# A change to a kernel

A Trainium2 kernel in Tile for eight cores. Each change is traced through the code before it is run; then its result is given, and at the end why.

## The inputs

From the reference program:

~~~python
D_MODEL = 1024
BATCH = 1
SEQ = 256
DEPTH = 2
CHUNK = 64
Q_BLOCK = 128
EPS = 1e-6
A_HEADS = 4
A_DK = 64
A_DV = 2 * A_DK
B_HEADS = 4
B_DH = 64
IDX_HEADS = 8
IDX_DIM = 32
DSA_TOPK_MAX = 256
C_HEADS = 4
C_Q_LORA = 256
C_KV_LORA = 128
C_NOPE = 32
C_ROPE = 16
C_DV = 64
ROPE_THETA = 10000.0
REL_BUCKETS = 32
REL_MAX_DIST = 128
N_GROUPS = 4
EXPERTS_PER_GROUP = 8
N_EXPERTS = N_GROUPS * EXPERTS_PER_GROUP
TOP_K_IN_GROUP = 2
D_EXPERT = 512
MOE_BLOCK = 256
IN_SPLITS = (A_HEADS * 2 * A_DK, A_HEADS * 2 * A_DK, A_HEADS * A_DV,
             B_HEADS * B_DH, B_HEADS * B_DH, B_HEADS * B_DH,
             IDX_HEADS * IDX_DIM, IDX_DIM, IDX_HEADS,
             C_Q_LORA, C_KV_LORA, C_ROPE)
D_IN = sum(IN_SPLITS)
D_MIX = A_HEADS * A_DV + B_HEADS * B_DH + C_HEADS * C_DV
kernel_name = "hymba_style_diff_dsa_mla_hiermoe"
_drawn_inputs = setup_float32
def setup_float32(seed: int = 0) -> dict:
    key = jax.random.key(0)
    ks = jax.random.split(key, 24)
    f32 = jnp.float32
    def nrm(k, shape, scale):
        return jax.random.normal(k, shape, f32) * scale
    def gain(k, shape):
        return 1.0 + 0.02 * jax.random.normal(k, shape, f32)
    return {
        "x": nrm(ks[0], (BATCH, SEQ, D_MODEL), 1.0),
        "w_in": nrm(ks[1], (DEPTH, D_MODEL, D_IN), D_MODEL ** -0.5),
        "w_out": nrm(ks[2], (DEPTH, D_MIX, D_MODEL), D_MIX ** -0.5),
        "norm_mix": gain(ks[3], (DEPTH, D_MODEL)),
        "norm_ffn": gain(ks[4], (DEPTH, D_MODEL)),
        "rel_bias": nrm(ks[5], (REL_BUCKETS, A_HEADS + B_HEADS), 0.5),
        "lam_q1": nrm(ks[6], (DEPTH, A_DK), 0.1),
        "lam_k1": nrm(ks[7], (DEPTH, A_DK), 0.1),
        "lam_q2": nrm(ks[8], (DEPTH, A_DK), 0.1),
        "lam_k2": nrm(ks[9], (DEPTH, A_DK), 0.1),
        "diff_subln": gain(ks[10], (DEPTH, A_DV)),
        "mla_q_norm": gain(ks[11], (DEPTH, C_Q_LORA)),
        "mla_kv_norm": gain(ks[12], (DEPTH, C_KV_LORA)),
        "w_uq": nrm(ks[13], (DEPTH, C_Q_LORA, C_HEADS * (C_NOPE + C_ROPE)), C_Q_LORA ** -0.5),
        "w_ukv": nrm(ks[14], (DEPTH, C_KV_LORA, C_HEADS * (C_NOPE + C_DV)), C_KV_LORA ** -0.5),
        "w_group": nrm(ks[15], (DEPTH, D_MODEL, N_GROUPS), D_MODEL ** -0.5),
        "b_group": nrm(ks[16], (DEPTH, N_GROUPS), 0.01),
        "w_expert": nrm(ks[17], (DEPTH, D_MODEL, N_EXPERTS), D_MODEL ** -0.5),
        "b_expert": nrm(ks[18], (DEPTH, N_EXPERTS), 0.01),
        "w_gate": nrm(ks[19], (DEPTH, N_EXPERTS, D_MODEL, D_EXPERT), D_MODEL ** -0.5),
        "w_up": nrm(ks[20], (DEPTH, N_EXPERTS, D_MODEL, D_EXPERT), D_MODEL ** -0.5),
        "w_down": nrm(ks[21], (DEPTH, N_EXPERTS, D_EXPERT, D_MODEL), D_EXPERT ** -0.5),
        "norm_final": gain(ks[22], (D_MODEL,)),
    }
def setup_float32(seed=0):
    import zlib
    import numpy as np
    out = dict(_drawn_inputs(seed))
    spreads = {}
    factors = {'mla_q_norm': 4.51,
     'mla_kv_norm': 3.78,
     'b_group': 4.081,
     'b_expert': 3.679,
     'norm_final': 8.009,
     'lam_q2': 4.663}
    for name, (base, spread) in spreads.items():
        noise = np.random.default_rng([zlib.crc32(name.encode()), seed]).standard_normal(out[name].shape)
        drawn = base * np.exp(spread * noise) if base else spread * noise
        out[name] = __import__('jax').numpy.asarray(drawn.astype(out[name].dtype))
    for name, factor in factors.items():
        out[name] = (out[name] * factor).astype(out[name].dtype)
    return out
def setup_inputs():
    return {k: jnp.asarray(v).astype(jnp.bfloat16) for k, v in setup_float32(0).items()}
~~~

## The kernel

This version passes the check below. Parts that the changes do not touch are left out, as marked.

~~~python
import math
import numpy as np
import ml_dtypes
from concourse import mybir
import concourse.bass as bass
import concourse.tile as tile
BF = mybir.dt.bfloat16
F32 = mybir.dt.float32
HF = mybir.dt.float16
I32 = mybir.dt.int32
Op = mybir.AluOpType
AF = mybir.ActivationFunctionType
AX = mybir.AxisListType
GROUPS = [list(range(8))]
NEG = -1.0e30
EPS = 1e-6
RING = 14
def input_shard_spec():
    ax = ("core_a", "core_b", "hbm")
    return {
        "w_gate": (None, ax, None, None),
        "w_up": (None, ax, None, None),
        "w_down": (None, ax, None, None),
    }
def _bucket(rel):
    half, exact = 16, 8
    ret = np.where(rel > 0, half, 0)
    n = np.abs(rel)
    nf = np.maximum(n, 1).astype(np.float32)
    large = exact + (
        np.log(nf / np.float32(exact)).astype(np.float32) / np.float32(math.log(128 / exact)) * np.float32(half - exact)
    ).astype(np.int32)
    large = np.minimum(large, half - 1)
    return ret + np.where(n < exact, n, large)
# ... lines 35 to 67 left out
def kernel(tc, ins, outs):
# ... lines 69 to 73 left out
    pid = nc.sync.partition_id()
    half, hd = pid % 2, pid // 2
# ... lines 76 to 78 left out
    with contextlib.ExitStack() as st:
        cst = st.enter_context(tc.sbuf_pool(name="cst", bufs=1))
        wp = st.enter_context(tc.sbuf_pool(name="wp", bufs=1))
        ring = st.enter_context(tc.sbuf_pool(name="ring", bufs=RING))
        wk = st.enter_context(tc.sbuf_pool(name="wk", bufs=1))
        w2 = st.enter_context(tc.sbuf_pool(name="w2", bufs=1))
        psp = st.enter_context(tc.psum_pool(name="psp", bufs=8))
        dr = st.enter_context(tc.tile_pool(name="dr", bufs=1, space=bass.MemoryType.DRAM))
        def bank(shape=(128, 512), dt=F32):
            return psp.tile(list(shape), dt, name="bank", tag="bank")
        def warm(n, behind=None):
            w = bank()
            if behind is not None:
                nc.tensor.matmul(w[0:32, 0:32], lhsT=onesf[0:32, 0:32], rhs=behind, start=True, stop=True)
            for _ in range(n):
                nc.tensor.matmul(w[:, :], lhsT=cb[:, 0:128], rhs=cb[:, 0:512], start=True, stop=True)
        dep = mybir.DependencyInfo(mybir.DependencyClass.Sync, mybir.DependencyReason.DATA)
        chain = []
        last = {}
        holds = []
        def after(inst, prev):
            if prev is not None:
                tc.add_manual_dep(inst.ins, prev.ins.name, dep, reason="pool order")
            return inst
        def chained(out, in_, us=1.6):
            d = nc.sync.dma_start(out=out, in_=in_)
            fly = 0.0
            for i in range(len(chain) - 1, -1, -1):
                fly += chain[i][1]
                if fly >= 4.4:
                    tc.add_manual_dep(d.ins, chain[i][0].ins.name, dep, reason="pace")
                    break
            for h in holds:
                tc.add_manual_dep(d.ins, h[0].ins.name, dep, reason="behind the exchange")
                h[1] -= us
            while holds and holds[0][1] <= 0:
                holds.pop(0)
            chain.append((d, us))
        def hold(inst):
            holds.append([inst, 4.5])
        ET = mybir.EngineType
        st.enter_context(tc.manual_schedule(engines={ET.PE, ET.Activation, ET.DVE}))
        def plain(o, i, us=0.0):
            return nc.sync.dma_start(out=o, in_=i)
        x = ins["x"]
        xt = wk.tile([128, 2, 1024], BF, name="xt", tag="bigx")
        for j in range(2):
            plain(xt[:, j, :], x[0][128 * j : 128 * j + 128, :])
        cf = cst.tile([128, packed.shape[1]], F32, name="cf")
        nc.scalar.dma_start(out=cf[:], in_=dconst[:, :])
        cb = cf[:].bitcast(BF)
        C = {k: cb[:, o : o + n] for k, (o, n) in coff.items()}
        ident = C["ident"]
        ropek = cf[:, packed.shape[1] - 64 :].rearrange("p (j f) -> p j f", j=2)
        gbf = cst.tile([128, 5, 8], BF, name="gbf")
        nc.scalar.dma_start(out=gbf[:, 0:2, :], in_=ins["norm_mix"][:, :].rearrange("l (p k) -> p l k", k=8))
        gst = cst.tile([8, 128], BF, name="gst")
# ... lines 136 to 139 left out
        mhalf = cst.tile([128, 4], F32, name="mhalf")
        nc.gpsimd.memset(mhalf[:], -0.5)
        wexpt = cst.tile([128, 1], F32, name="wexpt")
        nc.scalar.activation(wexpt[:], mhalf[:, 0:1], AF.Exp)
        wz, wqk, wob, wuq, wukv, wr_b = {}, {}, {}, {}, {}, {}
        def attn_loads(l):
            wv = ins["w_in"][l].rearrange("(p k) f -> p k f", k=8)
            wz[l] = wp.tile([128, 8, 888], BF, name="wz", tag="wz")
            wqk[l] = wp.tile([128, 8, 384], BF, name="wqk", tag="wqk")
            wuq[l] = wp.tile([128, 2, 48], BF, name="wuq", tag="wuq")
            wukv[l] = wp.tile([128, 96], BF, name="wukv", tag="wukv")
            return [
                (wz[l][:, :, 0:296], wv[:, :, 2304:2600], 1.84),
                (wz[l][:, :, 296:696], wv[:, :, 2600:3000], 2.48),
                (wz[l][:, :, 696:824], wv[:, :, bass.ds(hd * 128 + 1024, 128)], 1.46),
                (wqk[l][:, :, 128:256], wv[:, :, bass.ds(hd * 128 + 512, 128)], 1.46),
                (wqk[l][:, :, 0:128], wv[:, :, bass.ds(hd * 128, 128)], 1.46),
                (wuq[l][:], ins["w_uq"][l].rearrange("(k p) f -> p k f", p=128)[:, :, bass.ds(hd * 48, 48)], 0.14),
                (wukv[l][:], ins["w_ukv"][l][:, bass.ds(hd * 96, 96)], 0.14),
                (wqk[l][:, :, 320:384], wv[:, :, bass.ds(hd * 64 + 1792, 64)], 0.73),
                (wqk[l][:, :, 256:320], wv[:, :, bass.ds(hd * 64 + 1536, 64)], 0.73),
                (wz[l][:, :, 824:888], wv[:, :, bass.ds(hd * 64 + 2048, 64)], 0.73),
            ]
        def load_out_weights(l):
            wob[l] = wp.tile([128, 2, 1024], BF, name="wob", tag="wob")
            chained(wob[l][:, 0, :], ins["w_out"][l][bass.ds(hd * 128, 128), :], 0.8)
            chained(wob[l][0:64, 1, :], ins["w_out"][l][bass.ds(hd * 64 + 512, 64), :], 0.4)
            chained(wob[l][64:128, 1, :], ins["w_out"][l][bass.ds(hd * 64 + 768, 64), :], 0.4)
            wr_b[l] = (wp.tile([128, 32], BF, name="wrg", tag="wrg"), wp.tile([128, 256], BF, name="wre", tag="wre"))
            chained(wr_b[l][0][:], ins["w_group"][l].rearrange("(p k) f -> p (k f)", k=8), 0.1)
            chained(wr_b[l][1][:], ins["w_expert"][l].rearrange("(p k) f -> p (k f)", k=8), 0.1)
        tab = cst.tile([32, 2], BF, name="tab")
        hc = cst.tile([128, 160], F32, name="hc")
        hot = cst.tile([32, 256], F32, name="hot")
        def load_tables():
            with nc.allow_non_contiguous_dma("tiny table columns"):
                plain(tab[:].unsqueeze(2), ins["rel_bias"][:, :].rearrange("b (g h) -> b g h", g=2)[:, :, bass.ds(hd, 1)])
            plain(hot[:], dhot[bass.ds(half, 1), :, :].rearrange("o p f -> (o p) f"))
            plain(hc[:], dhalf[bass.ds(half, 1), :, :].rearrange("o p f -> (o p) f"))
        loads0 = attn_loads(0)
        chained(*loads0[0])
        load_tables()
        for ld_ in loads0[1:]:
            chained(*ld_)
        maskt = hc[:, 0:128].bitcast(BF)
        oht = hot[:].bitcast(BF)
        ropeq = hc[:, 128:160]
        lamt = wk.tile([2, 4, 64], BF, name="lamt", tag="hh")
        rbias = cst.tile([32, 2, 40], BF, name="rbias")
        wik4, wkr, wuqg, wukvg = {}, {}, {}, {}
        identh = cst.tile([128, 128], HF, name="identh")
        gTm = cst.tile([128, 16], F32, name="gTm")
        g_mix = [gTm[:, 8 * l : 8 * l + 8] for l in range(2)]
        hT = wk.tile([128, 256, 8], HF, name="hT", tag="hT")
        junk = wk.tile([128, 2, 1024], BF, name="junk", tag="ypart")
        gT = cst.tile([128, 32], F32, name="gT")
        nc.vector.tensor_copy(gTm[:].rearrange("p (a k) -> p a k", k=8), gbf[:, 0:2, :])
        warm(5)
        ssx = [wk.tile([128, 1], F32, name=f"ssx{j}") for j in range(2)]
        rx = [wk.tile([128, 1], F32, name=f"rx{j}") for j in range(2)]
        rx2 = [wk.tile([128, 1], F32, name=f"rx2{j}") for j in range(2)]
        dgx = [wk.tile([128, 128], HF, name=f"dgx{j}") for j in range(2)]
# ... lines 202 to 208 left out
        wik4[0] = wk.tile([128, 8, 4, 32], BF, name="wik4", tag="xsel")
        nc.scalar.copy(wik4[0][:], wz[0][:, :, 256:288].unsqueeze(2).to_broadcast([128, 8, 4, 32]))
        nc.vector.tensor_scalar(dgx[0][:], identh[:], rx2[0][:], 0.0, Op.mult, Op.add)
        tpx = {}
        def xtrans(j, q4):
            tp = tpx[j, q4] = bank((128, 4, 128))
            for k in range(4):
                nc.tensor.matmul(tp[:, k, :], lhsT=xt[:, j, 4 * q4 + k :: 8], rhs=dgx[j][:], start=True, stop=True)
        def xevac(j, q4):
            nd = 4 if q4 == 0 else 2
            ks = slice(4 * q4, 4 * q4 + nd)
            nc.vector.tensor_tensor(
                hT[:, 128 * j : 128 * j + 128, ks].rearrange("p t k -> p k t"),
                tpx[j, q4][:, 0:nd, :],
                g_mix[0][:, ks].unsqueeze(2).to_broadcast([128, nd, 128]),
                Op.mult,
            )
            for k in range(nd, 4):
                kk = 4 * q4 + k
                nc.scalar.activation(hT[:, 128 * j : 128 * j + 128, kk], tpx[j, q4][:, k, :], AF.Identity, scale=g_mix[0][:, kk : kk + 1])
# ... lines 229 to 233 left out
        for i, n in enumerate(("lam_q1", "lam_k1", "lam_q2", "lam_k2")):
            after(nc.gpsimd.dma_start(out=lamt[:, i, :], in_=ins[n][:, :]), rxi)
        bp = bank((2, 512))
        nc.tensor.matmul(bp[:, :], lhsT=tab[:], rhs=oht, start=True, stop=True)
        bvt = cst.tile([2, 512], BF, name="bvt")
        nc.scalar.copy(bvt[:], bp[:, :])
        scr = dr.tile([2, 512], BF, name="scr")
        scri = after(nc.gpsimd.dma_start(out=scr[:, :], in_=bvt[:]), rxi)
# ... lines 242 to 249 left out
        iota1f = cst.tile([128, 32], F32, name="iota1f")
        onesf = cst.tile([128, 128], F32, name="onesf")
        iota32 = cst.tile([32, 32], F32, name="iota32")
        identf = cst.tile([128, 128], F32, name="identf")
        nc.gpsimd.memset(onesf[:], 1.0)
        oneh = cst.tile([128, 1], HF, name="oneh")
        nc.gpsimd.memset(oneh[:], 1.0)
        epst = cst.tile([128, 1], F32, name="epst")
        nc.gpsimd.memset(epst[:], EPS)
        lam_init = [0.8 - 0.6 * math.exp(-0.3 * l) for l in range(2)]
        nlam = cst.tile([128, 2], F32, name="nlam")
        lamb = cst.tile([128, 2], F32, name="lamb")
        for l in range(2):
            nc.gpsimd.memset(lamb[:, l : l + 1], -lam_init[l])
        g_sub = cst.tile([128, 2], F32, name="g_sub")
        rbf = cst.tile([32, 2, 40], F32, name="rbf")
        qsc = 48.0 ** -0.5
        xT = wk.tile([128, 8, 32], F32, name="xT0")
# ... lines 268 to 271 left out
        def late_loads(behind):
            for sl, n in ((slice(0, 4), "b_group"), (slice(8, 40), "b_expert")):
                after(nc.gpsimd.dma_start(out=rbias[:, :, sl], in_=ins[n][:, :].partition_broadcast(32)), behind)
        def later_constants():
            after(nc.gpsimd.tensor_copy(iota1f[:], C["iota1"]), last["rope"])
            after(nc.gpsimd.tensor_scalar(iota32[:], C["iota1"][0:32, :], -1.0, 0.0, Op.add, Op.add), last["rope"])
            after(nc.gpsimd.tensor_copy(identf[:], ident), last["rope"])
            for l in range(2):
                after(nc.gpsimd.tensor_scalar(g_sub[:, l : l + 1], gT[:, 24 + l : 25 + l], 1.0 - lam_init[l], 0.0, Op.mult, Op.add), last["rope"])
        lam_t = {}
        def lambdas0():
            lp = wk.tile([2, 2, 64], F32, name="lp", tag="xgf")
            ls = cst.tile([2, 2], F32, name="ls")
            for i in range(2):
                nc.vector.scalar_tensor_tensor(lp[:, i, :], lamt[:, 2 * i, :], 1.0, lamt[:, 2 * i + 1, :], Op.mult, Op.mult, accum_out=ls[:, i : i + 1])
            le = cst.tile([2, 2], F32, name="le")
            nc.scalar.activation(le[:], ls[:], AF.Exp)
            lam_t["le"] = le
        def lambdas1():
            le = lam_t["le"]
            ld = cst.tile([2, 2], F32, name="ld")
            nc.vector.scalar_tensor_tensor(ld[:], C["ident"][0:2, 0:2], le[:, 1:2], C["ident"][0:2, 0:2], Op.mult, Op.mult)
            ld2 = cst.tile([2, 2], F32, name="ld2")
            nc.vector.scalar_tensor_tensor(ld2[:], C["ident"][0:2, 0:2], le[:, 0:1], ld[:], Op.mult, Op.subtract)
            lam_t["ld2"] = ld2
        def lambdas2():
            pla = bank((128, 2))
            nc.tensor.matmul(pla[:, :], lhsT=onesf[0:2, :], rhs=lam_t["ld2"][:], start=True, stop=True)
            for l in range(2):
                nc.scalar.activation(nlam[:, l : l + 1], pla[:, l : l + 1], AF.Identity, scale=-1.0, bias=lamb[:, l : l + 1])
        def residual():
            nc.gpsimd.memset(rbias[:, :, 4:8], -3.0e38)
            after(nc.gpsimd.tensor_copy(rbf[:], rbias[:]), last["an"])
            tpo = bank((128, 8, 32), BF)
            for k in range(8):
                nc.tensor.transpose(tpo[:, k, :], xo[:, k::8], ident[0:32, 0:32])
            nc.scalar.copy(xT[:], tpo[:])
        xo = wk.tile([32, 1024], BF, name="xo", tag="xrow")
        plain(xo[:], x[0][bass.ds(pid * 32, 32), :])
        biasT = cst.tile([128, 2, 256], BF, name="biasT")
        biasA = cst.tile([128, 256], BF, name="biasA")
        wexp = {}
        pieces = ([], [])
        def load_expert(l, kind, e):
            t = ring.tile([128, 4096], BF, name="we", tag="we")
# ... lines 317 to 326 left out
            else:
                src = ins[kind][l, e].rearrange("(p k) f -> p (k f)", k=8)
                w = 2048 // n
                for i in range(2 * n):
                    pieces[0].append((t[:, w * i : w * i + w], src[:, w * i : w * i + w], 1.6 / n))
        def expert_loads(l, which):
            pieces[0].clear()
            pieces[1].clear()
            for k, e in which:
                load_expert(l, k, e)
            return pieces[0] + pieces[1]
        order = [(k, e) for k in ("w_gate", "w_up") for e in range(4)]
        down = [("w_down", e) for e in range(4)]
        def load_bias(prev):
            for i in range(2):
                v = scr[i, 16:272]
                v = bass.AP(v.tensor, v.offset, [[32, 8], [1, 16], [1, 256]])
                after(nc.gpsimd.dma_start(out=biasT[:, i, :], in_=v), prev)
        for p in expert_loads(0, order[:2]):
            chained(*p)
        load_out_weights(0)
        for p in expert_loads(0, order[2:]) + expert_loads(0, down):
            chained(*p)
        def softmax_rows(ps, pname):
            nm = w2.tile([128, 1], F32, name=pname + "nm")
            nc.vector.tensor_reduce(nm[:], ps, AX.X, Op.max, negate=True)
            pe = w2.tile([128, 256], HF, name=pname + "pe")
            sm = w2.tile([128, 1], F32, name=pname + "sm")
            nc.scalar.activation(pe[:], ps, AF.Exp, bias=nm[:], accum_out=sm[:])
            rs = w2.tile([128, 1], F32, name=pname + "rs")
            nc.vector.reciprocal(rs[:], sm[:])
            return pe, rs
        def transpose_p(src, name):
            tps = bank((128, 2, 128), HF)
            for j in range(2):
                nc.tensor.transpose(tps[:, j, :], src[:, 128 * j : 128 * j + 128], identh[:])
            o = w2.tile([128, 2, 128], HF, name=name)
            return tps, o
        def prep_index(l):
            wik4[l] = wk.tile([128, 8, 4, 32], BF, name="wik4", tag="xsel")
            nc.scalar.copy(wik4[l][:], wz[l][:, :, 256:288].unsqueeze(2).to_broadcast([128, 8, 4, 32]))
        def prep_rope(l, prev=None):
            wkr[l] = wk.tile([128, 8, 32], BF, name="wkr", tag="wkr")
            after(nc.gpsimd.tensor_copy(wkr[l][:, :, 0:16], wz[l][:, :, 680:696]), prev)
            after(nc.gpsimd.tensor_copy(wkr[l][:, :, 16:24], wz[l][:, :, 688:696]), prev)
            return after(nc.gpsimd.tensor_copy(wkr[l][:, :, 24:32], wz[l][:, :, 680:688]), prev)
        def prep_latent(l, prev=None):
            wuqg[l] = wk.tile([128, 2, 64], HF, name="wuqg", tag="wuqg")
            for f in range(2):
                after(nc.gpsimd.tensor_scalar(wuqg[l][:, f, 0:48], wuq[l][:, f, :], g_q[l][:, f : f + 1], qsc, Op.mult, Op.mult), prev)
            after(nc.gpsimd.tensor_copy(wuqg[l][:, :, 48:56], wuqg[l][:, :, 40:48]), prev)
            nc.gpsimd.tensor_copy(wuqg[l][:, :, 56:64], wuqg[l][:, :, 32:40])
            wukvg[l] = wk.tile([128, 96], HF, name="wukvg", tag="wukvg")
            last[l] = after(nc.gpsimd.tensor_scalar(wukvg[l][:], wukv[l][:], g_kv[l], 0.0, Op.mult, Op.add), prev)
        def attention(l, hT):
            hk = [hT[:, :, k] for k in range(8)]
            hq = wk.tile([128, 8, 8, 16], HF, name="hq", tag="th")
# ... lines 384 to 391 left out
            ikT = wk.tile([128, 256], HF, name="ikT", tag="ikT")
# ... lines 393 to 396 left out
            iw = wk.tile([128, 8], F32, name="iw", tag="iw")
# ... lines 398 to 402 left out
            iqT = wk.tile([128, 2, 128], HF, name="iqT", tag="iqT")
            nc.vector.tensor_copy(iqT[:], ps_iq[:])
            dg = wk.tile([128, 4, 128], HF, name="dg", tag="ysl")
# ... lines 406 to 415 left out
            rl = wk.tile([128, 4, 2, 256], HF, name="rl", tag="yq")
# ... lines 417 to 428 left out
            cT = wk.tile([128, 4, 128], HF, name="cT", tag="cT")
            nc.scalar.copy(cT[:].rearrange("p a b -> p (a b)"), ps_c[:, :])
            csq = wk.tile([128, 4, 128], HF, name="csq", tag="hTm")
# ... lines 432 to 446 left out
            ps_k = bank((128, 256))
            for k in range(8):
                nc.tensor.matmul(ps_k[:, :], lhsT=wqk[l][:, k, 128:256], rhs=hk[k], start=k == 0, stop=k == 7)
            kAT = wk.tile([128, 256], HF, name="kAT", tag="kAT")
            nc.scalar.copy(kAT[:], ps_k[:])
            sc = [wk.tile([128, 256], F32, name=f"sc{i}", tag=f"sc{i}") for i in range(2)]
            m8 = wk.tile([128, 8, 8], F32, name="m8", tag="m8")
            state = [psc[:, :], 0]
            def rounds(n):
                for _ in range(n):
                    cur, r = state
                    nc.vector.max(m8[:, r, :], cur)
                    nc.vector.match_replace(sc[r % 2][:], m8[:, r, :], cur, -3.0e38)
                    state[0], state[1] = sc[r % 2][:], r + 1
# ... lines 461 to 470 left out
            for j in range(2):
                for k in range(8):
                    nc.tensor.matmul(pkr[:, j, :], lhsT=hT[:, 128 * j : 128 * j + 128, k], rhs=wkr[l][:, k, :], start=k == 0, stop=k == 7)
            ce = wk.tile([128, 4], F32, name="ce", tag="ce")
            nc.scalar.activation(ce[:, 0:3], pc[:, 256:259], AF.Identity, bias=epst[:])
            cr = wk.tile([128, 4], F32, name="cr", tag="cr")
            last["cr"] = nc.gpsimd.tensor_tensor(cr[:, 0:3], ce[:, 0:3], mhalf[:, 0:3], Op.pow)
            rounds(3)
            ps_q = bank((128, 128))
            for k in range(8):
                nc.tensor.matmul(ps_q[:, :], lhsT=wqk[l][:, k, 0:128], rhs=hql[k], start=k == 0, stop=k == 7)
            qAT = wk.tile([128, 128], HF, name="qAT", tag="qAT")
            nc.scalar.activation(qAT[:], ps_q[:], AF.Identity, scale=0.125)
            vv = wk.tile([128, 2, 192], HF, name="vv", tag="vv")
            pvs = []
            def values(j):
                pv = bank((128, 192))
                for k in range(8):
                    nc.tensor.matmul(pv[:, :], lhsT=hT[:, 128 * j : 128 * j + 128, k], rhs=wz[l][:, k, 696:888], start=k == 0, stop=k == 7)
                pvs.append(pv)
            if l == 0:
                after(nc.gpsimd.tensor_tensor(biasA[:], biasT[:, 0, :], maskt, Op.add), last["cr"])
# ... lines 493 to 498 left out
            kq = wk.tile([128, 2, 48], HF, name="kq", tag="kq")
            rk = w2.tile([128, 2, 32], F32, name="rk")
            nc.vector.tensor_tensor(rk[:], pkr[:], ropek, Op.mult)
            nc.gpsimd.tensor_tensor(kq[:, :, 32:48], rk[:, :, 0:16], rk[:, :, 16:32], Op.add)
            qq = wk.tile([128, 48], HF, name="qq", tag="qq")
            vC = wk.tile([128, 2, 64], HF, name="vC", tag="vC")
            rq = w2.tile([128, 32], F32, name="rq")
# ... lines 506 to 510 left out
            nmA = [w2.tile([128, 1], F32, name=f"nmA{m}") for m in range(2)]
            peA = [w2.tile([128, 256], HF, name=f"peA{m}") for m in range(2)]
            smA = w2.tile([128, 2], F32, name="smA")
# ... lines 514 to 520 left out
            qkT = wk.tile([48, 3, 128], HF, name="qkT", tag="qkT")
# ... lines 522 to 527 left out
            rsA = w2.tile([128, 2], F32, name="rsA")
            nc.vector.reciprocal(rsA[:], smA[:])
            c1 = w2.tile([128, 1], F32, name="c1")
            nc.vector.tensor_tensor(c1[:], rsA[:, 1:2], nlam[:, l : l + 1], Op.mult)
            t1 = w2.tile([128, 256], HF, name="t1")
# ... lines 533 to 540 left out
            nc.tensor.matmul(plc[:, :], lhsT=qkT[:, 0, :], rhs=qkT[:, 1:3, :].rearrange("p a b -> p (a b)"), start=False, stop=True)
            ps_bk = bank((64, 256))
            for k in range(8):
                nc.tensor.matmul(ps_bk[:, :], lhsT=wqk[l][:, k, 320:384], rhs=hk[k], start=k == 0, stop=k == 7)
            ps_bq = bank((64, 128))
            for k in range(8):
                nc.tensor.matmul(ps_bq[:, :], lhsT=wqk[l][:, k, 256:320], rhs=hql[k], start=k == 0, stop=k == 7)
            nmC = w2.tile([128, 1], F32, name="nmC")
            nc.vector.tensor_reduce(nmC[:], plc[:, :], AX.X, Op.max, negate=True)
            peC = w2.tile([128, 256], HF, name="peC")
            smC = w2.tile([128, 1], F32, name="smC")
            nc.scalar.activation(peC[:], plc[:, :], AF.Exp, bias=nmC[:], accum_out=smC[:])
            aw = wk.tile([128, 256], HF, name="aw", tag="aw")
            nc.vector.scalar_tensor_tensor(aw[:], peA[0][:], rsA[:, 0:1], t1[:], Op.mult, Op.add)
            rounds(1)
            rsC = w2.tile([128, 1], F32, name="rsC")
            nc.vector.reciprocal(rsC[:], smC[:])
            pCn = wk.tile([128, 256], HF, name="pCn", tag="pCn")
# ... lines 559 to 561 left out
            kBT = wk.tile([64, 256], HF, name="kBT", tag="kBT")
            nc.scalar.copy(kBT[:], ps_bk[:])
            qBT = wk.tile([64, 128], HF, name="qBT", tag="qBT")
# ... lines 565 to 568 left out
            an = w2.tile([128, 1], F32, name="an")
            jk3 = w2.tile([128, 128], HF, name="jk2")
            nc.scalar.activation(jk3[:], po[:], AF.Square, scale=128.0 ** -0.5, accum_out=an[:])
            an2 = w2.tile([128, 1], F32, name="an2")
            nc.gpsimd.tensor_scalar(an2[:], an[:], EPS, 0.0, Op.add, Op.add)
            an3 = w2.tile([128, 1], F32, name="an3")
# ... lines 575 to 585 left out
            oA = wk.tile([128, 128], HF, name="oA", tag="oA")
            nc.scalar.activation(oA[:], po[:], AF.Identity, scale=an3[:])
            mixA = wk.tile([128, 128], HF, name="mixA", tag="mixA")
# ... lines 589 to 591 left out
            mixB = wk.tile([128, 128], HF, name="mixB", tag="mixB")
# ... lines 593 to 597 left out
            selb = wk.tile([128, 256], BF, name="selb", tag="selb")
# ... lines 599 to 604 left out
            pBn = wk.tile([128, 256], HF, name="pBn", tag="pBn")
            nc.vector.tensor_scalar(pBn[:], pB[:], rB[:], 0.0, Op.mult, Op.add)
            bTT = w2.tile([128, 2, 128], HF, name="pBT")
# ... lines 608 to 615 left out
            yp = wk.tile([128, 1024], HF, name="yp", tag="t2")
# ... lines 617 to 623 left out
            yr = wk.tile([128, 1024], HF, name="yr", tag="yr")
            with tc.collective(replica_groups=GROUPS, shared_outs=[yr[:]], sems=1, stream="y") as cc:
                (rv,) = cc.sems
                inc = cc.remote_dma_broadcast_einops(yr[:], yp[:], remote_sem=rv, rearrange="R (S t) f -> S (R t) f")
                cc.wait_inc(rv, inc, acquire=[yr[:]])
            return yr
        def moe(l, yr, xT):
            wrf = wk.tile([128, 8, 40], F32, name="wrf", tag="wrf")
# ... lines 632 to 639 left out
            x2 = wk.tile([128, 8, 32], F32, name=f"x2_{l}")
            nc.vector.tensor_tensor(x2[:], px[:], xT[:], Op.add)
            sq = wk.tile([128, 8, 32], BF, name="sq", tag="sq")
            nc.scalar.activation(sq[:], x2[:], AF.Square)
            xgb = wk.tile([128, 8, 32], HF, name="xgb", tag="xgb")
# ... lines 645 to 648 left out
            G = wk.tile([32, 33], F32, name="G", tag="G")
            ms = w2.tile([32, 1], F32, name="ms")
# ... lines 651 to 659 left out
            xrow = wk.tile([32, 1024], HF, name="xrow", tag="xrow")
            nc.scalar.copy(xrow[:, 0:512], prow[0][:, :])
            nc.scalar.copy(xrow[:, 512:1024], prow[1][:, :])
            lg = wk.tile([32, 48], F32, name="lg", tag="lg")
            nc.vector.scalar_tensor_tensor(lg[:, 0:40], pr2[:, 0:40], G[:, 32:33], rbf[:, l, :], Op.mult, Op.add)
            xa = wk.tile([128, 2, 1024], HF, name="xa", tag="hT" if l else "bigx")
            with tc.collective(replica_groups=GROUPS, shared_outs=[xa[:]], sems=1, stream="x") as cc:
                (rv,) = cc.sems
                inc = cc.remote_dma_broadcast_einops(xa[:], xrow[:], remote_sem=rv, repeat="R (h t) f -> S (R t) h f", sizes={"h": 2})
                cc.wait_inc(rv, inc, acquire=[xa[:]])
            gl8 = lg[:, 0:8]
            gm = wk.tile([32, 8], F32, name="gm", tag="gm")
            gi = wk.tile([32, 8], mybir.dt.uint32, name="gi", tag="gi")
            nc.vector.max(gm[:], gl8)
            nc.vector.max_index(gi[:], gm[:], gl8)
            gne = wk.tile([32, 4], F32, name="gne", tag="gne")
            nc.vector.tensor_tensor(gne[:], gi[:, 0:1].to_broadcast([32, 4]), iota32[:, 0:4], Op.not_equal)
            ngm = wk.tile([32, 1], F32, name="ngm", tag="ngm")
            nc.vector.tensor_scalar(ngm[:], gm[:, 0:1], -1.0, 0.0, Op.mult, Op.add)
            ge = wk.tile([32, 4], F32, name="ge", tag="ge")
            gs = wk.tile([32, 1], F32, name="gs", tag="gs")
            nc.scalar.activation(ge[:], lg[:, 0:4], AF.Exp, bias=ngm[:], accum_out=gs[:])
            el = wk.tile([32, 4, 8], F32, name="el", tag="el")
            nc.vector.scalar_tensor_tensor(el[:], gne[:].unsqueeze(2).to_broadcast([32, 4, 8]), -1.0e30, lg[:, 8:40].rearrange("p (g e) -> p g e", g=4), Op.mult, Op.add)
            em = wk.tile([32, 8], F32, name="em", tag="em")
            ei = wk.tile([32, 8], mybir.dt.uint32, name="ei", tag="ei")
            elf = el[:].rearrange("p g e -> p (g e)")
            nc.vector.max(em[:], elf)
            e2 = wk.tile([32, 1], F32, name="e2", tag="e2")
            nc.scalar.activation(e2[:], em[:, 0:1], AF.Exp, bias=em[:, 1:2], scale=-1.0)
            nc.vector.max_index(ei[:], em[:], elf)
            o1 = wk.tile([32, 32], F32, name="o1", tag="o1")
            nc.vector.tensor_tensor(o1[:], ei[:, 0:1].to_broadcast([32, 32]), iota32[:], Op.is_equal)
            o2 = wk.tile([32, 32], F32, name="o2", tag="o2")
            nc.vector.tensor_tensor(o2[:], ei[:, 1:2].to_broadcast([32, 32]), iota32[:], Op.is_equal)
            dn = wk.tile([32, 1], F32, name="dn", tag="dn")
            nc.vector.scalar_tensor_tensor(dn[:], e2[:], 1.0, gs[:], Op.add, Op.mult)
            o3 = wk.tile([32, 32], F32, name="o3", tag="o3")
            nc.vector.scalar_tensor_tensor(o3[:], o2[:], e2[:], o1[:], Op.mult, Op.add)
            g1 = wk.tile([32, 1], F32, name="g1", tag="g1")
            nc.vector.reciprocal(g1[:], dn[:])
            last["g"] = nc.vector.tensor_scalar(G[:, 0:32], o3[:], g1[:], 0.0, Op.mult, Op.add)
            GA = wk.tile([128, 2, 33], F32, name="GA", tag="GA")
            with tc.collective(replica_groups=GROUPS, shared_outs=[GA[:]], sems=1, stream="g") as cc:
                (rv,) = cc.sems
                inc = cc.remote_dma_broadcast_einops(GA[:], G[:], remote_sem=rv, repeat="R (h t) f -> S (R t) h f", sizes={"h": 2})
                cc.wait_inc(rv, inc, acquire=[GA[:]])
            if l == 1:
                feed(last["g"], len(rest))
            mk = wk.tile([128, 2, 4], BF, name="mk", tag="mk")
            nc.vector.tensor_scalar(mk[:], GA[:, :, bass.ds(vpid * 4, 4)], 0.0, 0.0, Op.is_gt, Op.add)
            gmy = wk.tile([128, 2, 4], F32, name="gmy", tag="gmy")
            nc.vector.tensor_copy(gmy[:], GA[:, :, bass.ds(vpid * 4, 4)])
            rhl = wk.tile([128, 2, 2], BF, name="rhl", tag="rhl")
# ... lines 714 to 722 left out
            rm = wk.tile([128, 8], F32, name="rm", tag="rm")
            nc.vector.scalar_tensor_tensor(rm[:], prk[:, 0:8], 1.0, mk[:].rearrange("p j e -> p (j e)"), Op.add, Op.mult)
            cmax = wk.tile([128, 1], I32, name="cmax", tag="cmax")
            nc.vector.tensor_reduce(cmax[:], prk[:, 8:12], AX.X, Op.max)
            ypart = wk.tile([128, 2, 1024], BF, name="ypart", tag="ypart")
            def moe_round(first):
                D = wk.tile([128, 8, 32], BF, name="D", tag="D")
                nc.vector.tensor_tensor(D[:], iota1f[:].unsqueeze(1).to_broadcast([128, 8, 32]), rm[:].unsqueeze(2).to_broadcast([128, 8, 32]), Op.is_equal)
                Dv = D[:].rearrange("p (j e) s -> p j (e s)", j=2)
                DG = wk.tile([128, 8, 32], BF, name="DG", tag="DG")
# ... lines 733 to 738 left out
                xsel = wk.tile([128, 8, 128], HF, name="xsel", tag="xsel")
# ... lines 740 to 745 left out
                rs = wk.tile([128, 1], F32, name="rslot", tag="rslot")
                nc.vector.tensor_reduce(rs[:], prs[:, :], AX.X, Op.add)
                rsh = wk.tile([128, 1], F32, name="rsh", tag="rsh")
                nc.vector.tensor_scalar(rsh[:], rs[:], 0.5, 0.0, Op.mult, Op.add)
                rs2 = wk.tile([128, 1], F32, name="rs2", tag="rs2")
# ... lines 751 to 754 left out
                DT = wk.tile([128, 2, 128], BF, name="DT", tag="DT")
# ... lines 756 to 761 left out
                th = wk.tile([128, 512], F32, name="th", tag="th")
                nc.scalar.activation(th[:], pg[:, :], AF.Tanh, scale=rsh[:])
                t2 = wk.tile([128, 512], F32, name="t2", tag="t2")
                nc.vector.scalar_tensor_tensor(t2[:], th[:], 1.0, pg[:, :], Op.add, Op.mult)
                hh = wk.tile([128, 512], BF, name="hh", tag="hh")
                thp = [bank((128, 2, 128), BF) for _ in range(2)]
                hTm = wk.tile([128, 4, 128], BF, name="hTm", tag="hTm")
# ... lines 769 to 774 left out
                ysl = wk.tile([128, 1024], BF, name="ysl", tag="ysl")
# ... lines 776 to 806 left out
            yq = wk.tile([128, 2, 1024], BF, name="yq", tag="yq")
            with tc.collective(replica_groups=GROUPS, shared_outs=[yq[:]], sems=1, stream="q") as cc:
                (rv,) = cc.sems
                inc = cc.remote_dma_broadcast_einops(yq[:], ypart[:], remote_sem=rv, rearrange="R (S t) j f -> S (R t) j f")
                cc.wait_inc(rv, inc, acquire=[yq[:]])
            px = bank((128, 8, 32))
            for k in range(8):
                for j in range(2):
                    nc.tensor.matmul(px[:, k, 16 * j : 16 * j + 16], lhsT=yq[:, j, k::8], rhs=C["selm"], start=True, stop=True)
            x3 = wk.tile([128, 8, 32], F32, name=f"x3_{l}")
            nc.vector.tensor_tensor(x3[:], px[:], x2[:], Op.add)
            return x3
        def rstd_rows(xv, paired=False):
            sq = wk.tile([128, 8, 32], BF, name="sq3", tag="sq")
            if paired:
                nc.scalar.activation(sq[:].rearrange("p k (h t) -> p k h t", h=2), xv, AF.Square)
            else:
                nc.scalar.activation(sq[:], xv[:], AF.Square)
            pr = bank((32, 4))
            for k in range(8):
                nc.tensor.matmul(pr[:, 0:1], lhsT=sq[:, k, :], rhs=C["ones"][:, 0:1], start=k == 0, stop=k == 7)
            ms = w2.tile([32, 1], F32, name="ms")
            nc.vector.tensor_scalar(ms[:], pr[:, 0:1], 1.0 / 1024.0, EPS, Op.mult, Op.add)
            r = w2.tile([32, 1], F32, name="rr")
            ri = nc.gpsimd.tensor_tensor(r[:], ms[:], mhalf[0:32, 0:1], Op.pow)
            return r, ri
        yr = attention(0, hT)
        loads1 = attn_loads(1)
        for ld_ in loads1[:3]:
            chained(*ld_)
        x3 = moe(0, yr, xT)
        prep_index(1)
        xg = wk.tile([128, 8, 32], F32, name="xgf", tag="xgf")
        nc.vector.tensor_tensor(xg[:], x3[:], g_mix[1].unsqueeze(2).to_broadcast([128, 8, 32]), Op.mult)
        r, ri = rstd_rows(x3)
        hold(last["q"])
        for ld_ in loads1[3:]:
            chained(*ld_)
        prep_rope(1, ri)
        prep_latent(1, ri)
        dgr = wk.tile([32, 32], F32, name="dgr")
# ... lines 848 to 850 left out
        ho = wk.tile([128, 32, 8], HF, name="ho")
        hoi = nc.vector.tensor_tensor(ho[:].rearrange("p t k -> p k t"), xg[:], pbr[:, :].unsqueeze(1).to_broadcast([128, 8, 32]), Op.mult)
        hold(hoi)
        load_out_weights(1)
        for p in expert_loads(1, order[:7]):
            chained(*p)
        hT1 = wk.tile([128, 256, 8], HF, name="hT1", tag="hT")
        hT1f = hT1[:].rearrange("p (r t) k -> p r (t k)", t=32)
        with tc.collective(replica_groups=GROUPS, shared_outs=[hT1f], sems=1, stream="h") as cc:
            (rv,) = cc.sems
            inc = cc.remote_dma_broadcast_einops(hT1f, ho[:].rearrange("p t k -> p (t k)"), remote_sem=rv, repeat="R p f -> S p R f")
            cc.wait_inc(rv, inc, acquire=[hT1f])
        warm(9)
        rest = []
        def feed(mark, n):
            if not rest:
                rest.extend(expert_loads(1, order[7:]) + expert_loads(1, down))
            hold(mark)
            for p in rest[:n]:
                chained(*p)
            del rest[:n]
        yr = attention(1, hT1)
        x5 = moe(1, yr, x3)
        xg = wk.tile([128, 8, 32], HF, name="xgo", tag="xgf")
# ... lines 875 to 881 left out
        orow = [wk.tile([32, 512], BF, name=f"orow{f}") for f in range(2)]
        oa = [pl_.tile([128, 2, 512], BF, name=f"oa{f}", tag=tg) for f, (pl_, tg) in enumerate(((wk, "bigx"), (wp, "wqk")))]
# ... lines 884 to 887 left out
        for f in (1, 0):
            with tc.collective(replica_groups=GROUPS, shared_outs=[oa[f][:]], sems=1, stream=f"o{f}") as cc:
                (rv,) = cc.sems
                inc = cc.remote_dma_broadcast_einops(oa[f][:], orow[f][:], remote_sem=rv, repeat="R (h t) f -> S (R t) h f", sizes={"h": 2})
                cc.wait_inc(rv, inc, acquire=[oa[f][:]])
            (nc.scalar if f else nc.sync).dma_start(out=ov[:, :, 512 * f : 512 * f + 512], in_=oa[f][:])
~~~

## The check

Each version is built for the chip and then run in the instruction-level simulator with its race detector on. The run must end, and the outputs must be finite and agree with the reference within bounds. A version can fail by a data race, a semaphore race, a deadlock, NaN or inf, wrong values, a read of memory that it has not written, or a refusal by the build. The simulator fills memory that was never written with NaN and refuses most reads of bytes that still belong to an earlier tile. Tile gives a tile its slot at its first write; tiles of one tag take their slots in the order in which the code first writes them, while other ready work may be reordered; a deadlock over slots is found when the kernel is built.

## Change 1, to the kernel above

~~~diff
--- before.py
+++ after.py
@@ -14,7 +14,7 @@
 GROUPS = [list(range(8))]
 NEG = -1.0e30
 EPS = 1e-6
-RING = 14
+RING = 12
 def input_shard_spec():
     ax = ("core_a", "core_b", "hbm")
     return {
@@ -141,24 +141,39 @@
         nc.gpsimd.memset(mhalf[:], -0.5)
         wexpt = cst.tile([128, 1], F32, name="wexpt")
         nc.scalar.activation(wexpt[:], mhalf[:, 0:1], AF.Exp)
-        wz, wqk, wob, wuq, wukv, wr_b = {}, {}, {}, {}, {}, {}
+        wz, wh, wob, wuq, wukv, wr_b = {}, {}, {}, {}, {}, {}
+        wsrc, wpk = {}, {}
+        SEG = ((512, 128), (0, 128), (1792, 64), (1536, 64), (1024, 128), (2048, 64))
+        POS = (0, 128, 256, 320, 384, 512)
+        def row_load(l):
+            wsrc[l] = wp.tile([128, 2304], BF, name="wsrc", tag="wsrc")
+            wv = ins["w_in"][l].rearrange("(p k) f -> p k f", k=8)[:, bass.ds(pid, 1), 0:2304]
+            return (wsrc[l][:].unsqueeze(1), wv, 1.82)
+        def pack(l, i, eng):
+            if l not in wpk:
+                wpk[l] = wp.tile([128, 8, 576], BF, name="wpk", tag="wpk")
+            c0, n = SEG[i]
+            o = wpk[l][:].rearrange("p (h b) c -> p h b c", b=2)[:, :, :, POS[i] : POS[i] + n]
+            v = wsrc[l][:, c0 : c0 + 4 * n].rearrange("p (h c) -> p h c", h=4).unsqueeze(2).to_broadcast([128, 4, 2, n])
+            return (eng.copy if eng is nc.scalar else eng.tensor_copy)(o, v)
+        def exchange(l, prev=None):
+            wh[l] = wp.tile([128, 8, 576], BF, name="wh", tag="wh")
+            with tc.collective(replica_groups=GROUPS, shared_outs=[wh[l][:]], sems=1, stream=f"w{l}") as cc:
+                (rv,) = cc.sems
+                inc = cc.remote_dma_broadcast_einops(wh[l][:], wpk[l][:], remote_sem=rv, rearrange="R P S F -> S P R F")
+                last["ex"] = cc.last_trigger
+                after(cc.last_trigger, prev)
+                cc.wait_inc(rv, inc, acquire=[wh[l][:]])
         def attn_loads(l):
             wv = ins["w_in"][l].rearrange("(p k) f -> p k f", k=8)
-            wz[l] = wp.tile([128, 8, 888], BF, name="wz", tag="wz")
-            wqk[l] = wp.tile([128, 8, 384], BF, name="wqk", tag="wqk")
+            wz[l] = wp.tile([128, 8, 696], BF, name="wz", tag="wz")
             wuq[l] = wp.tile([128, 2, 48], BF, name="wuq", tag="wuq")
             wukv[l] = wp.tile([128, 96], BF, name="wukv", tag="wukv")
             return [
                 (wz[l][:, :, 0:296], wv[:, :, 2304:2600], 1.84),
                 (wz[l][:, :, 296:696], wv[:, :, 2600:3000], 2.48),
-                (wz[l][:, :, 696:824], wv[:, :, bass.ds(hd * 128 + 1024, 128)], 1.46),
-                (wqk[l][:, :, 128:256], wv[:, :, bass.ds(hd * 128 + 512, 128)], 1.46),
-                (wqk[l][:, :, 0:128], wv[:, :, bass.ds(hd * 128, 128)], 1.46),
                 (wuq[l][:], ins["w_uq"][l].rearrange("(k p) f -> p k f", p=128)[:, :, bass.ds(hd * 48, 48)], 0.14),
                 (wukv[l][:], ins["w_ukv"][l][:, bass.ds(hd * 96, 96)], 0.14),
-                (wqk[l][:, :, 320:384], wv[:, :, bass.ds(hd * 64 + 1792, 64)], 0.73),
-                (wqk[l][:, :, 256:320], wv[:, :, bass.ds(hd * 64 + 1536, 64)], 0.73),
-                (wz[l][:, :, 824:888], wv[:, :, bass.ds(hd * 64 + 2048, 64)], 0.73),
             ]
         def load_out_weights(l):
             wob[l] = wp.tile([128, 2, 1024], BF, name="wob", tag="wob")
@@ -177,6 +192,7 @@
             plain(hot[:], dhot[bass.ds(half, 1), :, :].rearrange("o p f -> (o p) f"))
             plain(hc[:], dhalf[bass.ds(half, 1), :, :].rearrange("o p f -> (o p) f"))
         loads0 = attn_loads(0)
+        chained(*row_load(0))
         chained(*loads0[0])
         load_tables()
         for ld_ in loads0[1:]:
@@ -209,6 +225,12 @@
         wik4[0] = wk.tile([128, 8, 4, 32], BF, name="wik4", tag="xsel")
         nc.scalar.copy(wik4[0][:], wz[0][:, :, 256:288].unsqueeze(2).to_broadcast([128, 8, 4, 32]))
         nc.vector.tensor_scalar(dgx[0][:], identh[:], rx2[0][:], 0.0, Op.mult, Op.add)
+        pack(0, 0, nc.scalar)
+        pack(0, 2, nc.scalar)
+        pack(0, 1, nc.vector)
+        after(pack(0, 4, nc.gpsimd), rxi)
+        pki = after(pack(0, 5, nc.gpsimd), rxi)
+        hold(pki)
         tpx = {}
         def xtrans(j, q4):
             tp = tpx[j, q4] = bank((128, 4, 128))
@@ -231,14 +253,16 @@
         xevac(0, 0)
         nc.vector.tensor_scalar(dgx[1][:], identh[:], rx2[1][:], 0.0, Op.mult, Op.add)
         xevac(0, 1)
+        pack(0, 3, nc.vector)
+        exchange(0, pki)
         for i, n in enumerate(("lam_q1", "lam_k1", "lam_q2", "lam_k2")):
-            after(nc.gpsimd.dma_start(out=lamt[:, i, :], in_=ins[n][:, :]), rxi)
+            plain(lamt[:, i, :], ins[n][:, :])
         bp = bank((2, 512))
         nc.tensor.matmul(bp[:, :], lhsT=tab[:], rhs=oht, start=True, stop=True)
         bvt = cst.tile([2, 512], BF, name="bvt")
         nc.scalar.copy(bvt[:], bp[:, :])
         scr = dr.tile([2, 512], BF, name="scr")
-        scri = after(nc.gpsimd.dma_start(out=scr[:, :], in_=bvt[:]), rxi)
+        nc.scalar.dma_start(out=scr[:, :], in_=bvt[:])
         xtrans(1, 0)
         xtrans(1, 1)
         xevac(1, 0)
@@ -345,7 +369,10 @@
         for p in expert_loads(0, order[:2]):
             chained(*p)
         load_out_weights(0)
-        for p in expert_loads(0, order[2:]) + expert_loads(0, down):
+        for p in expert_loads(0, order[2:4]):
+            chained(*p)
+        chained(*row_load(1))
+        for p in expert_loads(0, order[4:]) + expert_loads(0, down):
             chained(*p)
         def softmax_rows(ps, pname):
             nm = w2.tile([128, 1], F32, name=pname + "nm")
@@ -444,11 +471,6 @@
                     nc.tensor.matmul(psc[:, :], lhsT=lt, rhs=rl[:, h, tt, :], start=False, stop=n == 8)
             if l == 0:
                 lambdas2()
-            ps_k = bank((128, 256))
-            for k in range(8):
-                nc.tensor.matmul(ps_k[:, :], lhsT=wqk[l][:, k, 128:256], rhs=hk[k], start=k == 0, stop=k == 7)
-            kAT = wk.tile([128, 256], HF, name="kAT", tag="kAT")
-            nc.scalar.copy(kAT[:], ps_k[:])
             sc = [wk.tile([128, 256], F32, name=f"sc{i}", tag=f"sc{i}") for i in range(2)]
             m8 = wk.tile([128, 8, 8], F32, name="m8", tag="m8")
             state = [psc[:, :], 0]
@@ -471,6 +493,11 @@
             for j in range(2):
                 for k in range(8):
                     nc.tensor.matmul(pkr[:, j, :], lhsT=hT[:, 128 * j : 128 * j + 128, k], rhs=wkr[l][:, k, :], start=k == 0, stop=k == 7)
+            ps_k = bank((128, 256))
+            for k in range(8):
+                nc.tensor.matmul(ps_k[:, :], lhsT=wh[l][:, k, 0:128], rhs=hk[k], start=k == 0, stop=k == 7)
+            kAT = wk.tile([128, 256], HF, name="kAT", tag="kAT")
+            nc.scalar.copy(kAT[:], ps_k[:])
             ce = wk.tile([128, 4], F32, name="ce", tag="ce")
             nc.scalar.activation(ce[:, 0:3], pc[:, 256:259], AF.Identity, bias=epst[:])
             cr = wk.tile([128, 4], F32, name="cr", tag="cr")
@@ -478,7 +505,7 @@
             rounds(3)
             ps_q = bank((128, 128))
             for k in range(8):
-                nc.tensor.matmul(ps_q[:, :], lhsT=wqk[l][:, k, 0:128], rhs=hql[k], start=k == 0, stop=k == 7)
+                nc.tensor.matmul(ps_q[:, :], lhsT=wh[l][:, k, 128:256], rhs=hql[k], start=k == 0, stop=k == 7)
             qAT = wk.tile([128, 128], HF, name="qAT", tag="qAT")
             nc.scalar.activation(qAT[:], ps_q[:], AF.Identity, scale=0.125)
             vv = wk.tile([128, 2, 192], HF, name="vv", tag="vv")
@@ -486,7 +513,7 @@
             def values(j):
                 pv = bank((128, 192))
                 for k in range(8):
-                    nc.tensor.matmul(pv[:, :], lhsT=hT[:, 128 * j : 128 * j + 128, k], rhs=wz[l][:, k, 696:888], start=k == 0, stop=k == 7)
+                    nc.tensor.matmul(pv[:, :], lhsT=hT[:, 128 * j : 128 * j + 128, k], rhs=wh[l][:, k, 384:576], start=k == 0, stop=k == 7)
                 pvs.append(pv)
             if l == 0:
                 after(nc.gpsimd.tensor_tensor(biasA[:], biasT[:, 0, :], maskt, Op.add), last["cr"])
@@ -541,10 +568,10 @@
             nc.tensor.matmul(plc[:, :], lhsT=qkT[:, 0, :], rhs=qkT[:, 1:3, :].rearrange("p a b -> p (a b)"), start=False, stop=True)
             ps_bk = bank((64, 256))
             for k in range(8):
-                nc.tensor.matmul(ps_bk[:, :], lhsT=wqk[l][:, k, 320:384], rhs=hk[k], start=k == 0, stop=k == 7)
+                nc.tensor.matmul(ps_bk[:, :], lhsT=wh[l][:, k, 256:320], rhs=hk[k], start=k == 0, stop=k == 7)
             ps_bq = bank((64, 128))
             for k in range(8):
-                nc.tensor.matmul(ps_bq[:, :], lhsT=wqk[l][:, k, 256:320], rhs=hql[k], start=k == 0, stop=k == 7)
+                nc.tensor.matmul(ps_bq[:, :], lhsT=wh[l][:, k, 320:384], rhs=hql[k], start=k == 0, stop=k == 7)
             nmC = w2.tile([128, 1], F32, name="nmC")
             nc.vector.tensor_reduce(nmC[:], plc[:, :], AX.X, Op.max, negate=True)
             peC = w2.tile([128, 256], HF, name="peC")
@@ -706,6 +733,11 @@
                 cc.wait_inc(rv, inc, acquire=[GA[:]])
             if l == 1:
                 feed(last["g"], len(rest))
+            else:
+                for i in (0, 2, 4):
+                    pack(1, i, nc.scalar)
+                for i in (1, 3, 5):
+                    pack(1, i, nc.vector)
             mk = wk.tile([128, 2, 4], BF, name="mk", tag="mk")
             nc.vector.tensor_scalar(mk[:], GA[:, :, bass.ds(vpid * 4, 4)], 0.0, 0.0, Op.is_gt, Op.add)
             gmy = wk.tile([128, 2, 4], F32, name="gmy", tag="gmy")
@@ -760,7 +792,9 @@
                         for e in range(4):
                             nc.tensor.matmul(pp[32 * e : 32 * e + 32, :], lhsT=xsel[:, k, 32 * e : 32 * e + 32], rhs=wexp[(l, kind, e)][:, 512 * k : 512 * k + 512], start=k == 0, stop=k == 7, tile_position=(0, 32 * e))
                 th = wk.tile([128, 512], F32, name="th", tag="th")
-                nc.scalar.activation(th[:], pg[:, :], AF.Tanh, scale=rsh[:])
+                thi = nc.scalar.activation(th[:], pg[:, :], AF.Tanh, scale=rsh[:])
+                if first and l == 0:
+                    exchange(1, thi)
                 t2 = wk.tile([128, 512], F32, name="t2", tag="t2")
                 nc.vector.scalar_tensor_tensor(t2[:], th[:], 1.0, pg[:, :], Op.add, Op.mult)
                 hh = wk.tile([128, 512], BF, name="hh", tag="hh")
@@ -832,16 +866,19 @@
             return r, ri
         yr = attention(0, hT)
         loads1 = attn_loads(1)
-        for ld_ in loads1[:3]:
+        x3 = moe(0, yr, xT)
+        hold(last["ex"])
+        chained(*loads1[0])
+        hold(last["q"])
+        for ld_ in loads1[1:]:
             chained(*ld_)
-        x3 = moe(0, yr, xT)
+        load_out_weights(1)
+        exl = expert_loads(1, order[:7])
+        chained(*exl[0])
         prep_index(1)
         xg = wk.tile([128, 8, 32], F32, name="xgf", tag="xgf")
         nc.vector.tensor_tensor(xg[:], x3[:], g_mix[1].unsqueeze(2).to_broadcast([128, 8, 32]), Op.mult)
         r, ri = rstd_rows(x3)
-        hold(last["q"])
-        for ld_ in loads1[3:]:
-            chained(*ld_)
         prep_rope(1, ri)
         prep_latent(1, ri)
         dgr = wk.tile([32, 32], F32, name="dgr")
@@ -851,8 +888,7 @@
         ho = wk.tile([128, 32, 8], HF, name="ho")
         hoi = nc.vector.tensor_tensor(ho[:].rearrange("p t k -> p k t"), xg[:], pbr[:, :].unsqueeze(1).to_broadcast([128, 8, 32]), Op.mult)
         hold(hoi)
-        load_out_weights(1)
-        for p in expert_loads(1, order[:7]):
+        for p in exl[1:]:
             chained(*p)
         hT1 = wk.tile([128, 256, 8], HF, name="hT1", tag="hT")
         hT1f = hT1[:].rearrange("p (r t) k -> p r (t k)", t=32)
@@ -880,7 +916,7 @@
             for f in range(2):
                 nc.tensor.matmul(pfs[f][:, k, :], lhsT=xg[:, k, :], rhs=identh[:, 64 * f : 64 * f + 64], start=True, stop=True)
         orow = [wk.tile([32, 512], BF, name=f"orow{f}") for f in range(2)]
-        oa = [pl_.tile([128, 2, 512], BF, name=f"oa{f}", tag=tg) for f, (pl_, tg) in enumerate(((wk, "bigx"), (wp, "wqk")))]
+        oa = [pl_.tile([128, 2, 512], BF, name=f"oa{f}", tag=tg) for f, (pl_, tg) in enumerate(((wk, "bigx"), (wp, "wh")))]
         ors = [orow[f][:].rearrange("t (p k) -> t k p", k=8) for f in range(2)]
         nc.vector.tensor_scalar(ors[0], pfs[0][:], r[:], 0.0, Op.mult, Op.add)
         nc.scalar.activation(ors[1], pfs[1][:], AF.Identity, scale=r[:])
~~~

### Trace

1. The diff, hunk by hunk.
 - `RING` goes from 14 to 12, which is the slot count of tag "we".
 - `wqk` goes. New are `row_load` (tag "wsrc"), `pack` (tag "wpk") and `exchange` (tag "wh", streams w0 and w1). `wz` shrinks to 696 columns and five loads go.
 - `row_load(0)` is chained first.
 - Five packs of layer 0 and `hold(pki)` are added.
 - A sixth pack and `exchange(0, pki)` are added. `lamt` moves to the SP queue and the `scr` store to the ACT queue; the name `scri` goes.
 - `row_load(1)` sits among the layer-0 expert loads.
 - `ps_k`/`kAT` move behind `pkr`. Five matmul groups read `wh`.
 - In `moe(0)`: six packs after the GA exchange, then `exchange(1, thi)` after the tanh.
 - The layer-1 loads move behind `moe(0)`, and one expert piece is chained early.
 - `oa[1]` takes tag "wh".

2. Space, in bytes per partition. `wz` loses 8·192·2 = 3072 and `wqk` 8·384·2 = 6144. Added are wsrc 2304·2 = 4608, wpk 8·576·2 = 9216 and wh 9216, together 23040. The pool wp grows by 13824. The ring loses two slots of 4096·2 = 8192, so 16384. The net is −2560, below a version that fits. `oa[1]` needs 2·512·2 = 2048 and fits the wh slot.

3. Are twelve slots enough? Layer 0 writes 4 gate, 4 up and 4 down tiles, exactly 12. Layer 1 writes `order[:7]`, then `order[7:]` and `down`: 7 + 1 + 4 = 12. The first of these, `chained(*exl[0])`, follows `moe(0)`, so it waits only for layer-0 readers. No layer-1 tile needs the slot of another. `exl` comes from `return pieces[0] + pieces[1]`, a new list, so the later `clear()` in `feed` does not empty it. The body of `load_expert` is partly left out, but it is unchanged.

4. Which columns arrive where? On core c, `row_load` takes rows 8p+c, columns 0..2303. `pack` takes `v = wsrc[l][:, c0 : c0 + 4 * n]` split by h and repeated over b, so block S = 2h+b holds head h; `hd = pid // 2` agrees.
 - i=0: c0 512, n 128, POS 0; the removed load was hd·128+512. Read as `0:128` for k.
 - i=1: c0 0, POS 128, read as `128:256` for q.
 - i=2: 1792, POS 256, read as `256:320`.
 - i=3: 1536, POS 320, read as `320:384`.
 - i=4: 1024, n 128, POS 384; i=5: 2048, n 64, POS 512 up to 576. `values` reads `384:576`, formerly 128 plus 64 in the same order.
 Every byte 0..575 of each block is covered. The pattern `"R P S F -> S P R F"` sends block S of core R to place R on core S, so `wh[:, k, :]` holds rows 8p+k, the same k as `hk[k]`. Values agree bit for bit.

5. Are the copies legal? Out is [128,4,2,n]; in has the same shape with step 0 on b. `wik4` already uses a broadcast of this rank on ACT. All operands are bf16 in SBUF, so the Pool copies touch no PSUM, which the Trainium skill's PSUM page forbids to Pool. The scalar engine gets `copy`, the others `tensor_copy`.

6. Can the layer-0 trigger leave before a pack is done? Packs 0, 2, 1, 4, 5 are written before `xtrans`, pack 3 before `exchange(0, pki)`. The send reads all of `wpk[0][:]`, so each of the six is a traced producer across ACT, DVE and Pool. `after(cc.last_trigger, prev)` only adds an edge. `rxi` must already exist here; the gap before `wik4[0]` is left out, while hunk context and the printed `xevac` calls leave only the transposes in the later gap, so it is set earlier.

7. Reuse in layer 1. `row_load(1)` writes the one wsrc slot: its DMA waits for all six layer-0 packs. Do those packs wait on anything behind it on SP? They need `wsrc[0]`, the first chained load, and, through the order on their engines, x-side work; the scalar ones also stand behind the copy from `wz[0]`. No cycle. `hold(pki)` delays expert loads behind a Pool copy that needs only that same load. `pack(1, 0, ...)` takes the wpk slot after the w0 send has read it, as `t2` takes the slot of `yp` after its send. `wh[1]` takes the slot of `wh[0]`, whose last readers are matmuls of `attention(0)`; the peers' writes are covered by `shared_outs`, as with the repeated `yr`.

8. Could `exchange(1, thi)` deadlock? The trigger waits for a tanh of the first round. The tanh needs `pg` and `rsh`, whose producers precede it and need nothing from w1. Every core sends before its own matmuls use `wh[1]`, so no core waits on a peer that waits on it. Parts of `moe_round` are left out; the `first and l == 0` guard issues the exchange once. Each collective asks for `sems=1`, and likely no increment of x, g or q meets the w wait.

9. The moved layer-1 loads. `wz[1]` is now first written after `moe(0)`. Readers `prep_index(1)`, `prep_rope(1, ri)` and `attention(1)` all follow in code. `last["ex"]` is set inside `moe(0)` before `hold(last["ex"])`. Hold arithmetic: 4.5 − 1.84 = 2.66, so the next load also carries the ex edge, together with the q edge. Only pacing.

10. The `scr` store. Formerly Pool stored and Pool loaded; now ACT stores. Issue order on one queue never ordered them: the Trainium skill's DMA page says two DMAs on one engine are unordered without the completion semaphore. So ordering rests on the traced access to tile `scr`, whose AP in `load_bias` keeps `v.tensor`. Its extent is 16 + 224 + 15 + 255 = 510, inside 512. The caller of `load_bias` is left out, and no printed line names `scri`. `lamt` on SP is written before `lambdas0`, with tracking on the tile.

11. `ps_k` moved. Its bank is now requested after `pkr`; `psc`, `pc`, `pkr` and `ps_k` are the visible live ones, under eight. `kAT` needs `qAT` as a partner, which is made later still, so no printed read precedes it. ACT now waits for w0 before `ce`; w0 needs neither `ce` nor `cr`. Each accumulation group still runs start to stop in k order.

12. Weighing. No step leads to a failure. The riskiest new access is the peers' write into `wh[1]` over `wh[0]`; `shared_outs=[wh[l][:]]` with the slot release closes it. What stays open is the builder's acceptance of the new exchange pattern and trigger edge, and the left-out lines. A pass is the forecast.

Verdict before the run: it passes the check (chance of passing: 79 in 100).

### Result

The version passed the check.

## Why change 1 passed

A near version read memory that it had not written, or went out of bounds:

~~~text
concourse.bass_interp.WorkerFailure: Worker process crashed during simulation: 1 (exit code 1), 2 (exit code 1), 3 (exit code 1), 4 (exit code 1), 5 (exit code 1), 6 (exit code 1), 7 (exit code 1), 8 (exit code 1)
Worker 1 raised RuntimeError: Attempt to read data for sbuf tensor wz_709 (id: 132) accessed memory that's potentially conflicting with
- wz_140 (line 169, id: 15)
(The other workers' errors are in this exception's `raised`, and on stderr.)
~~~

From that version to this one:

~~~diff
--- before.py
+++ after.py
@@ -868,8 +868,4 @@
         loads1 = attn_loads(1)
         x3 = moe(0, yr, xT)
-        prep_index(1)
-        xg = wk.tile([128, 8, 32], F32, name="xgf", tag="xgf")
-        nc.vector.tensor_tensor(xg[:], x3[:], g_mix[1].unsqueeze(2).to_broadcast([128, 8, 32]), Op.mult)
-        r, ri = rstd_rows(x3)
         hold(last["ex"])
         chained(*loads1[0])
@@ -880,4 +876,8 @@
         exl = expert_loads(1, order[:7])
         chained(*exl[0])
+        prep_index(1)
+        xg = wk.tile([128, 8, 32], F32, name="xgf", tag="xgf")
+        nc.vector.tensor_tensor(xg[:], x3[:], g_mix[1].unsqueeze(2).to_broadcast([128, 8, 32]), Op.mult)
+        r, ri = rstd_rows(x3)
         prep_rope(1, ri)
         prep_latent(1, ri)
~~~

The near version broke at the late load of `wz[1]`. The kernel before the change issued `loads1[:3]` before `moe(0)` and `loads1[3:]` after `prep_index(1)`. Columns 0:296 of `wz[1]` were therefore written well before `prep_index(1)` read 256:288. Change 1 moves every load of `attn_loads(1)` behind `moe(0)`, so the first writer of the new `wz` tile must still stand before that read.

`chained(*loads1[0])`, which writes `wz[l][:, :, 0:296]`, stands ahead of `prep_index(1)`. Tile gives the tile its slot at that write and traces the copy as a reader behind the DMA.

In the near version `prep_index(1)` came directly after `moe(0)`, before any load. Its `nc.scalar.copy` read `wz[1]` before any write. The message fits: a read of `wz_709` met memory potentially conflicting with `wz_140`, and the only printed tiles named "wz" are the two that `attn_loads` makes, one for layer 0 and one for layer 1. The only printed difference moves `prep_index(1)`, together with `xg` and `rstd_rows`, behind the loads. The deciding rule, slot at first write and refusal of another tile's bytes, comes from the stated check and the message.

On a chip. No chip run of this version is shown, and a pass in the simulator leaves that open.

The trace in hindsight. The forecast was right. Step 9 decided it: "`wz[1]` is now first written after `moe(0)`" and "`prep_index(1)`, `prep_rope(1, ri)` and `attention(1)` all follow in code"; it named the pair, though step 12 ranked `wh[1]` as riskier. Recounted: wp grows 13824, the ring loses 16384, net −2560; 12 ring tiles; last `scr` index 510; hold 4.5 − 1.84 = 2.66. Three statements are false, though none bears on the forecast. Step 1 says that five loads go, but the diff removes six: two into `wz` and four into `wqk`. Step 4 calls 0..575 bytes, but they are columns of two bytes each. Step 7 says that the Pool copy behind `hold(pki)` needs only the `wsrc[0]` load, but `pki` is also placed after `rxi`, as the sentence before it allows; there is still no cycle. Steps 3, 6, 8 and 10 lean partly on left-out lines. The pass settles step 12's doubt over the exchange pattern and trigger edge for the builder and simulator only. For the `wh` exchange, `wait_inc` executes nothing itself: later accesses of the buffer in `acquire=[wh[l][:]]` wait for the announced count.

To carry over. When a tile's loads are moved later across a helper that reads it, check that the load writing exactly those columns still precedes the helper in code; under a reused tag with `bufs=1`, as in `wp` here, an earlier read meets the previous tile's bytes.
